# A change to a kernel

A Trainium2 kernel in raw Bass. Each change is traced through the code before it is run; then its result is given, and at the end why.

## The inputs

From the reference program:

~~~python
D_MODEL = 1024
BATCH = 1
SEQ = 512
DEPTH = 2
HEAD_DIM = 64
ROPE_THETA = 10000.0
NORM_EPS = 1e-6
BLOCK = 128
A_HEADS = 6
IDX_HEADS = 8
IDX_DIM = 64
TOPK_MAX = 256
B_GROUPS = ((128, 1), (512, 4), (2048, 16))
B_HEADS_PER_GROUP = 4
B_HEADS = B_HEADS_PER_GROUP * len(B_GROUPS)
C_HEADS = 8
C_KV_HEADS = 2
C_WINDOW = 128
N_BRANCHES = 3
D_FF = 4 * D_MODEL
IN_WIDTHS = (A_HEADS * HEAD_DIM, HEAD_DIM, HEAD_DIM,
             IDX_HEADS * IDX_DIM, IDX_DIM, IDX_HEADS,
             B_HEADS * HEAD_DIM, B_HEADS * HEAD_DIM, B_HEADS * HEAD_DIM,
             C_HEADS * HEAD_DIM, C_KV_HEADS * HEAD_DIM, C_KV_HEADS * HEAD_DIM,
             N_BRANCHES * D_MODEL)
IN_WIDTH = sum(IN_WIDTHS)
CTX_LEN = 256
GRID_W = 64
FOURIER_WIDTH = D_MODEL // 4
N_FOURIER_HEADS = 4
FOURIER_HEAD_DIM = FOURIER_WIDTH // N_FOURIER_HEADS
V_HEAD_DIM = 64
QK_NOPE_DIM = 64
QK_ROPE_DIM = 32
QK_HEAD_DIM = QK_NOPE_DIM + QK_ROPE_DIM
MLA_WIDTH = N_MLA_HEADS * V_HEAD_DIM
N_MOD = 6
def setup_inputs(seed=0):
    out = dict(first_inputs(seed))
    for name, value in second_inputs(seed + 1).items():
        if name != "x":
            out[name + "_2"] = value
    return out
def setup_inputs(seed=0):
    import zlib
    import numpy as np
    out = dict(_drawn_inputs(seed))
    spreads = {}
    factors = {'idx_k_norm': 3.43,
     'sinks': 8.0,
     'ctx_2': 3.958,
     'g_mix_2': 8.0,
     'b_fourier_2': 8.0,
     'g_q_a_2': 8.0,
     'g_kv_a_2': 8.0,
     'g_ffn_2': 6.681,
     'b_dw_2': 6.765,
     'g_final_2': 2.822}
    for name, (base, spread) in spreads.items():
        noise = np.random.default_rng([zlib.crc32(name.encode()), seed]).standard_normal(out[name].shape)
        drawn = base * np.exp(spread * noise) if base else spread * noise
        out[name] = __import__('jax').numpy.asarray(drawn.astype(out[name].dtype))
    for name, factor in factors.items():
        out[name] = (out[name] * factor).astype(out[name].dtype)
    return out
~~~

## The kernel

This version passes the check below. Parts that the changes do not touch are left out, as marked.

~~~python
from contextlib import ExitStack
import numpy as np
import concourse.bass as bass
from concourse import mybir
P = 128
F32 = mybir.dt.float32
F32R = mybir.dt.float32r
I32 = mybir.dt.int32
ACT = mybir.ActivationFunctionType
ALU = mybir.AluOpType
AX = mybir.AxisListType
D = 1024
KT = D // P
T = 512
# ... lines 15 to 67 left out
assert len(ADA_AT) == ADA_SLABS
# ... lines 69 to 71 left out
    at, n = {}, 0
# ... lines 73 to 98 left out
assert all(sum(qbs.count(qb) for rounds in SELECT_AT.values() for qbs in rounds) == TOPK // 8 for qb in (1, 2, 3))
# ... lines 100 to 107 left out
def shape_constants():
# ... lines 109 to 117 left out
    assert masks.shape[1] == MASKS
# ... lines 119 to 126 left out
TC = 256
TA = T + TC
# ... lines 129 to 139 left out
def tiles2(l):
    sides = 2 if l == 0 else 1
    counts = [("win", 14 if l == 0 else 9), ("four", 2 * sides), ("wout", 8 * sides + 4)]
    for c, (_, pairs, _) in enumerate(FFN_CHUNKS):
        counts += [(f"up{c}", 2 * pairs * sides), (f"down{c}", 8 * sides + (4 if c == 2 else 0))]
    base = TILE_BASE2 if l == 0 else tiles2(0)["end"]
# ... lines 146 to 149 left out
    out["end"] = base
    return out
def slab2(l, c, i=0, step=0):
    return slab_of(SLAB_BASE2 + l * SLABS2 + c, 0, 0, i, step)
# ... lines 154 to 184 left out
UNIT2 = {0: 0, 1: len(UNITS2[0])}
def blocks2(l, u):
    return 2 * (TA if UNITS2[l][u][2] == 0 else TC) // P
def fourier_banks(l, side, c):
    return (6, 7) if side == c else (4, 5) if l or side else (0, 1)
def projections(l, p):
    first = ("K", "KC", "QA", "QB") if l == p == 0 else ("QA", "K", "QB", "KC")
    return first + (("VA", "VB", "VC") if p % 2 == 0 else ()) + (("QC",) if l == 0 else ())
BY_ACT, BY_DVE, SPLIT, BY_PE = "read by ScalarE", "read by VectorE", "queries split", "made by TensorE"
VALUES = {"VA": (0, 1), "VB": (2, 3), "VC": (4, 5)}
PLACES = [(0, "mid"), (0, "end"), (1, "end"), (2, "mid"), (2, "end"), (3, "mid"), (3, "end"), (4, "mid")]
def project_at(l, p, n, place_):
    if p >= PAIRS2 or (n, place_) not in PLACES[:len(projections(l, p))]:
        return None
    return PLACES.index((n, place_))
def works(engine, l, p):
    if engine == BY_PE:
        return projections(l, p)
    if engine == BY_ACT:
        return "K", "KC", "VC"
    if engine == SPLIT:
        return () if p == 0 else ("QA", "QB" if l else "QC")
    return ("QA", "QB", "QC", "VA", "VB") + (("K", "KC") if p else ())
def values_of(buf, p, name):
    first, last = VALUES[name]
    return buf[:, first:last + 1, (p % 4) * 2 * VH:((p % 4) + 2) * 2 * VH]
def projected_by(engine, l, p, n):
    pairs_ = [(m, i, None) for m in range(l + 1) for i in range(PAIRS2 if m < l else p)] + [(l, p, n)]
    return sum(name in works(engine, m, i)
               for m, i, upto in pairs_ if i < PAIRS2 for name in projections(m, i)[:upto])
def projected2(l, p, n=0):
    return projected_by(BY_PE, l, p, n)
def turn_ring_2():
    at, copied, chunk, counts = {}, [], {}, {"ACT": 0, "DVE": 0}
    def place_(key, engine):
        at[key] = len(copied)
        counts[engine] += 1
        copied.append((engine, counts[engine]))
    for l in range(DEPTH):
        for u in range(len(UNITS2[l]) + 1):
            if u < len(UNITS2[l]):
                for c in range(blocks2(l, u) // 4):
                    chunk[l, u, c] = len(chunk)
                    place_(("T", l, u, c), "ACT" if c else "DVE")
    return at, copied, chunk
RING2, COPIED2, CHUNK2 = turn_ring_2()
C2 = {}
_at = 0
for _name, _n in (("b_ada", 2 * 96), ("g_mix", 32), ("g_ffn", 32), ("g_final", 8), ("b_f", 4), ("g_q", 6),
                  ("g_kv", 2), ("w_dw", 2 * 3 * 44), ("b_dw", 2 * 44)):
    C2[_name] = _at
    _at += _n
SMALL2 = _at
def shape_constants_2():
    n_freq = RH // 4
    inv = (np.float32(10000.0) ** (-np.arange(n_freq, dtype=np.float32) / np.float32(n_freq))).astype(np.float32)
    t = np.arange(T)
    rows, cols = (t // 64).astype(np.float32), (t % 64).astype(np.float32)
    ang = np.concatenate([rows[:, None] * inv, cols[:, None] * inv], axis=1).astype(np.float32)
    cos, sin = np.cos(ang.astype(np.float64)).T, np.sin(ang.astype(np.float64)).T
    table = np.zeros((P, T))
    table[64:96] = np.concatenate([cos, cos])
    table[96:128] = np.concatenate([-sin, sin])
    table = table.astype(np.float32)
    ropes = np.concatenate([table, np.ones((P, TC), np.float32)], axis=1)
    ropes[0:64], ropes[96:P, T:] = 1.0, 0.0
    def dft(n, reps=1):
        a = 2.0 * np.pi * ((np.arange(n)[:, None] * np.arange(n)[None, :]) % n) / n
        return np.cos(a), np.sin(a)
    c64, s64 = dft(64)
    two = lambda a: np.kron(np.eye(2), a)
    chan = np.concatenate([two(c64), two(s64)], axis=1).astype(np.float32)
    pos = []
    for n in (T, TC):
        c, s_ = dft(n)
        scale = 1.0 / np.sqrt(n * 64.0)
        both = np.stack([c * scale, -s_ * scale], axis=1)
        pos.append(both.reshape(n // P, P, 2, n).transpose(1, 0, 2, 3).reshape(P, -1).astype(np.float32))
    return {"c_ropes": ropes, "c_dft": np.concatenate([chan, *pos], axis=1)}
class Names:
# ... lines 265 to 270 stand in the diff
    return l * per_layer + c + i * step, c % 2, l * (per_layer // 2) + c // 2 + i * (step // 2)
def two_stacks(nc, io, out):
    m, s = Names(), Names()
    with ExitStack() as ctx:
        at = 16512
        m.hT, at = place(nc, at, "hT", [P, KT, T])
# ... lines 277 to 284 stand in the diff
        m.mods, at = place(nc, at, "mods", [P, DEPTH, 6 * KT * 2])
        region = at = beside_weights(at)
        m.cosT, at = place(nc, region, "cosT", [P, T])
        m.sinT, at = place(nc, at, "sinT", [P, T])
        m.masks, at = place(nc, at, "masks", [P, MASKS])
        a_area = at = beside_weights(at)
        m.AQ, at = place(nc, at, "AQ", [P, 3, T])
        m.AK, at = place(nc, at, "AK", [P, T])
        iq_area = at
        m.IQ, at = place(nc, at, "IQ", [P, 4, T])
        ik_area = at
        m.IK, at = place(nc, at, "IK", [P, T])
        m.VC, at = place(nc, at, "VC", [P, QB, 2 * HD])
        m.VA, at = place(nc, at, "VA", [P, QB, HD])
        m.IW, at = place(nc, at, "IW", [P, QB, IDX_HEADS])
        cq_area = at
        m.CQ, at = place(nc, at, "CQ", [P, 4, T])
        m.CK, at = place(nc, at, "CK", [P, T])
        ma_area = at
        m.MA, at = place(nc, at, "MA", [P, 1152])
        m.ikraw, _ = place(nc, ma_area, "ikraw", [P, T])
        m.iknorm, _ = place(nc, ma_area + 2048, "iknorm", [P, T])
        m.OC, _ = place(nc, iq_area, "OC", [P, 4, T])
        m.OB, _ = place(nc, ik_area, "OB", [P, 2, T])
        m.OA, _ = place(nc, cq_area, "OA", [P, 3, T])
        m.mh, _ = place(nc, a_area, "mh", [P, KT, T], F32R)
        m.ml, _ = place(nc, a_area + 16384, "ml", [P, KT, T], F32R)
        b_area = at = beside_weights(at)
        assert a_area + 32768 <= b_area
        m.BQK, at = place(nc, at, "BQK", [P, 12, T])
# ... lines 315 to 323 stand in the diff
        m.Rs, at = place(nc, at, "Rs", [P, 2, P])
        m.den, at = place(nc, at, "den", [P, 8])
        m.top8, at = place(nc, at, "top8", [P, 3, 8])
        m.cs, at = place(nc, at, "cs", [P, KT, 64])
        m.rstd, at = place(nc, at, "rstd", [P, T])
        m.rtok, at = place(nc, at, "rtok", [P, QB])
        m.warm, at = place(nc, at, "warm", [P, 1])
        assert at <= 229376, at
        m.R, _ = place(nc, work, "R", [P, 2, T])
        m.xs, _ = place(nc, work + 4096, "xs", [P, 2, T])
        m.xc, _ = place(nc, work + 8192, "xc", [P, T])
        m.sg, _ = place(nc, work, "sg", [P, 6, T])
        m.mt, _ = place(nc, work + 12288, "mt", [P, 2, T])
        m.mtmp, _ = place(nc, work + 16384, "mtmp", [P, T])
        m.ur, _ = place(nc, work, "ur", [P, 2, T])
        m.us, _ = place(nc, work + 4096, "us", [P, 2, T])
        m.sq, _ = place(nc, work + 10240, "sq", [P, 2, T])
        m.vT, _ = place(nc, work + 10240, "vT", [P, 2, T])
        m.cosR, _ = place(nc, work + 14336, "cosR", [P, T])
        m.sinR, _ = place(nc, work + 16384, "sinR", [P, T])
        m.gsum, _ = place(nc, work + 14336, "gsum", [P, T])
        m.gsq, _ = place(nc, work + 16384, "gsq", [P, T])
        m.rik, _ = place(nc, work + 18432, "rik", [P, T])
        m.posi, _ = place(nc, work, "posi", [P, P], I32)
        m.ang, _ = place(nc, work + 512, "ang", [P, P])
        m.turns, _ = place(nc, work + 1024, "turns", [P, 2, P])
        m.red, _ = place(nc, work + 2048, "red", [P, 2, P])
        m.tab, _ = place(nc, work + 18432, "tab", [P, 2, P])
        m.cT, at = place(nc, region, "cT", [P, KT, TC])
        m.xch, at = place(nc, at + 64, "xch", [P, KT, TC], F32R)
        v_area = at - 4 * KT * TC
        m.V4, _ = place(nc, v_area, "V4", [P, 6, 2 * HG * VH])
        m.csq, _ = place(nc, at, "csq", [P, KT, TC])
        m.xcl, at = place(nc, at, "xcl", [P, KT, TC], F32R)
        m.sm2, at = place(nc, at, "sm2", [P, SMALL2])
        m.mod, at = place(nc, at, "mod", [P, DEPTH, 6, KT, 2])
        m.G, at = place(nc, at, "G", [P, DEPTH, 2, KT, 2])
        m.gG, at = place(nc, at, "gG", [P, KT])
        m.g2, at = place(nc, at, "g2", [P, KT])
        m.ropes, at = place(nc, at, "ropes", [P, TA])
        base2 = at = beside_weights(at)
        m.fT, at = place(nc, at, "fT", [P, 2, TA])
        assert at <= b_area
        m.crstd, _ = place(nc, base2, "crstd", [P, TC])
        m.cxn, _ = place(nc, base2 + 1024, "cxn", [P, 2, TC])
        o_area = at
        m.OT2, at = place(nc, at, "OT2", [P, PAIRS2, TA])
        m.cqr, _ = place(nc, o_area, "cqr", [P, 3, TA])
        m.ckvr, _ = place(nc, o_area + 9216, "ckvr", [P, TA])
        m.krr, _ = place(nc, o_area + 12288, "krr", [P, 2, TA])
        m.f2h, _ = place(nc, o_area, "f2h", [P, 2, TA], F32R)
        m.f2l, _ = place(nc, o_area + 6144, "f2l", [P, 2, TA], F32R)
        c_area = at
        m.cqh, at = place(nc, at, "cqh", [P, 3, TA], F32R)
        m.cql, at = place(nc, at, "cql", [P, 3, TA], F32R)
        m.ckvh, at = place(nc, at, "ckvh", [P, TA], F32R)
        m.ckvl, at = place(nc, at, "ckvl", [P, TA], F32R)
        m.dft, _ = place(nc, c_area, "dft", [P, 2 * P + QB * 2 * T + 2 * 2 * TC])
        w2_area = at
        m.S2, at = place(nc, at, "S2", [P, 4, TA])
        m.PT2, at = place(nc, at, "PT2", [P, 5, 4 * P])
        m.Rs2, at = place(nc, at, "Rs2", [P, 2, P])
        m.none, at = place(nc, at, "none", [P, 1])
        qs0, at = place(nc, at, "qs0", [P, T])
        ko1_area = at
        ko1, at = place(nc, at, "ko1", [P, TA])
        m.den2, at = place(nc, at, "den2", [P, 8])
        m.rden2, at = place(nc, at, "rden2", [P, 8])
        m.nmax2, at = place(nc, at, "nmax2", [P, 4])
        m.r1, at = place(nc, at, "r1", [P, T])
        qol1, _ = place(nc, at - 4 * T, "qol1", [P, T], F32R)
        m.roots, at = place(nc, at, "roots", [P, 4, QB])
        m.both, at = place(nc, at, "both", [P, 3, QB])
        m.warm2, at = place(nc, at, "warm2", [P, 1])
        assert at <= 229344, at
        m.AB, _ = place(nc, w2_area, "AB", [P, QB, 2, 2 * P])
        m.f2, _ = place(nc, w2_area + 8192, "f2", [P, 2, T])
        m.fw, _ = place(nc, w2_area + 15360, "fw", [P, 2, T // 2 + 1])
        x_area = 16512 + 4 * (KT * T + 6 * SLAB)
        m.Qw, _ = place(nc, x_area, "Qw", [P, TA])
        m.Kw, _ = place(nc, x_area + 4 * 4 * TA, "Kw", [P, TA])
        m.Qh, at = place(nc, x_area, "Qh", [P, 2, TA], F32R)
        m.Ql, at = place(nc, at, "Ql", [P, 2, TA], F32R)
        m.Kh, at = place(nc, at, "Kh", [P, 2, TA], F32R)
        m.Kl, at = place(nc, at, "Kl", [P, 2, TA], F32R)
        m.Qoh, _ = place(nc, at, "Qoh", [P, 2, TA], F32R)
        m.Qo, at = place(nc, at, "Qo", [P, 2, TA])
        qs1, at = place(nc, at, "qs1", [P, T])
        assert at <= x_area + 8 * KT * T
        m.qs = qs0, qs1
        ko0_area = v_area + 4 * 6 * 2 * HG * VH
        ko0, _ = place(nc, ko0_area, "ko0", [P, TA])
        m.Ko = ko0, ko1
        m.Koh = [place(nc, area, f"koh{i}", [P, TA], F32R)[0] for i, area in enumerate((ko0_area, ko1_area))]
# ... lines 418 to 425 stand in the diff
        m.cv, at = place(nc, at, "cv", [P, T])
# ... lines 427 to 437 stand in the diff
        inv, sign = m.sm1[:, 74:75], m.cst[:, 257:258]
        def sem(name):
            return ctx.enter_context(nc.semaphore(name))
        s.consts_in, s.pos_in = sem("consts_in"), sem("pos_in")
        s.h_in, s.out_done = [sem(f"h_in{i}") for i in range(KT // 2)], sem("out_done")
        s.hi_ready, s.lo_ready = sem("hi_ready"), sem("lo_ready")
        s.acc_ready = sem("acc_ready")
        s.acc_free = sem("acc_free")
        s.gate_free = sem("gate_free")
        s.swap_ready, s.rope_done = sem("swap_ready"), sem("rope_done")
        s.sq_ready, s.sq_used = sem("sq_ready"), sem("sq_used")
        s.var_ready, s.std_ready = sem("var_ready"), sem("std_ready")
        s.xn_ready, s.xh_ready = sem("xn_ready"), sem("xh_ready")
        s.x_ready = sem("x_ready")
        s.rstd_ready, s.rtok_done = sem("rstd_ready"), sem("rtok_done")
        s.gain_in = sem("gain_in")
        s.sig_ready = sem("sig_ready")
        s.ik_sq, s.ik_stat = sem("ik_sq"), sem("ik_stat")
        s.ik_var, s.ik_std = sem("ik_var"), sem("ik_std")
        s.ik_norm = sem("ik_norm")
        s.idx_done = sem("idx_done")
        s.l_done, s.l_free = sem("l_done"), sem("l_free")
        s.max_ready, s.exp_ready = sem("max_ready"), sem("exp_ready")
        s.t_done, s.t_copied = sem("t_done"), sem("t_copied")
        s.pv_done = sem("pv_done")
        s.rden_ready, s.o_ready = sem("rden_ready"), sem("o_ready")
        s.oh_ready, s.ol_ready = sem("oh_ready"), sem("ol_ready")
        s.mt_ready, s.mh_ready, s.m_ready = sem("mt_ready"), sem("mh_ready"), sem("m_ready")
        s.relu_ready = sem("relu_ready")
        s.uh_ready = sem("uh_ready")
        s.angles, s.tables, s.spread = sem("angles"), sem("tables"), sem("spread")
        s.mods_ready = sem("mods_ready")
        s.ada_done, s.rows_copied = sem("ada_done"), sem("rows_copied")
        s.rs_done, s.rs_copied = sem("rs_done"), sem("rs_copied")
        s.cs_clear, s.cs_ready = sem("cs_clear"), sem("cs_ready")
        s.vt_ready = sem("vt_ready")
        s.vb_turned, s.vb_copied = sem("vb_turned"), sem("vb_copied")
        s.masks_in = sem("masks_in")
        s.r_ready, s.r_used = sem("r_ready"), sem("r_used")
        s.h_squared = sem("h_squared")
        s.sm2_in, s.ctx_in = sem("sm2_in"), sem("ctx_in")
        s.dft_in = sem("dft_in")
        s.mod_ready = sem("mod_ready")
        s.kr_ready = sem("kr_ready")
        s.p2_done, s.p2_dve, s.p2_act = sem("p2_done"), sem("p2_dve"), sem("p2_act")
        s.q_hi, s.q_lo, s.kr_hi, s.kr_lo = sem("q_hi"), sem("q_lo"), sem("kr_hi"), sem("kr_lo")
        s.l2_done = sem("l2_done")
        s.max2_ready, s.exp2_ready = sem("max2_ready"), sem("exp2_ready")
        s.t2_done, s.r2_done, s.r2_copied = sem("t2_done"), sem("r2_done"), sem("r2_copied")
        s.t2_dve, s.t2_act, s.pv2_done = sem("t2_dve"), sem("t2_act"), sem("pv2_done")
        s.rden2_ready, s.o2_ready = sem("rden2_ready"), sem("o2_ready")
        s.oth_ready, s.mixed = sem("oth_ready"), sem("mixed")
        s.ab_done, s.ab_copied = sem("ab_done"), sem("ab_copied")
        s.f2_done, s.f2_copied = sem("f2_done"), sem("f2_copied")
        s.f2h_ready = sem("f2h_ready")
        s.f2_split, s.f2_sum = sem("f2_split"), sem("f2_sum")
        s.mid_ready, s.silu_ready = sem("mid_ready"), sem("silu_ready")
        s.gu_ready, s.gh_ready = sem("gu_ready"), sem("gh_ready")
        s.gl_ready = sem("gl_ready")
        s.final_ready = sem("final_ready")
        s.n_sum, s.n_used = sem("n_sum"), sem("n_used")
        s.n_var, s.n_std = sem("n_var"), sem("n_std")
        s.n_xn, s.n_xh, s.n_x = sem("n_xn"), sem("n_xh"), sem("n_x")
        s.n_inv, s.n_spread, s.r1_ready = sem("n_inv"), sem("n_spread"), sem("r1_ready")
        s.part_sq = sem("part_sq")
        s.first_in, s.first_hi, s.first_lo = sem("first_in"), sem("first_hi"), sem("first_lo")
        s.loaded = [ctx.enter_context(nc.semaphore(f"loaded{i}")) for i in range(2)]
        s.held = ctx.enter_context(nc.semaphore("held"))
        block = ctx.enter_context(nc.Block())
        def scores(u, par):
            return m.S4[:, 2 * (u % 2) + par, :]
        def out_of(j):
            return m.OA[:, j, :] if j < 3 else m.OB[:, j - 3, :] if j < 5 else m.OC[:, j - 5, :]
        def roots_of(name):
            return m.crstd[:, :] if name == "mix0c" else m.roots[:, NORMS2[name][0] % 4, 0:span_of(name)[0] // P]
        def rstd_of(name):
            return m.crstd[:, :] if name == "mix0c" else ps[4 + NORMS2[name][0] % 4][:, 0:span_of(name)[0]]
        def query(l, p, odd):
            slot = p % 2
            if odd:
# ... lines 518 to 568 left out
        def _(pe):
# ... lines 570 to 599 left out
            def tokens_tile(bank, slot, block_, col, n):
                slab_rest()
                for k in range(KT):
                    x_hi, x_lo = (x[:, k, block_ * P:(block_ + 1) * P] for x in (m.xh, m.xl))
# ... lines 604 to 614 left out
            def logits(l, step):
                u = max(v for v in range(N_UNITS) if STEP0[v] <= step)
                br, qb, i = UNITS[u]
                residue = slice(qb * P, (qb + 1) * P)
                if l or step >= 2:
                    pe.wait_ge(s.l_free, 2 * (l * STEPS1 + step - 1))
                if br == "C" and qb < 2:
                    pe.wait_ge(s.rope_done, l * ROPES1 + RP_C + 1 + i + 1 + 2)
                if br == "B":
                    for g in (1, 2):
                        q, k = m.BQK[:, 2 * g + i, residue], m.BQK[:, 6 + 2 * g + i, residue]
                        for par in range(2):
                            half = slice(HD * par, HD * (par + 1))
                            pe.matmul(ps[2 * (step % 2) + par][:, (g + 1) * P:(g + 2) * P], q[half, :], k[half, :],
                                      start=True, stop=True)
                    q = m.BQK[:, i, residue]
                    for j in range(QB):
                        rows, k0 = slice(32 * j, 32 * j + 32), max(j - 1, 0) * P
                        for par in range(2):
                            half = slice(HD * par, HD * (par + 1))
                            mm = pe.matmul(ps[2 * (step % 2) + par][rows, 0:2 * P], q[half, rows],
# ... lines 636 to 643 left out
                for par in range(2):
                    half = slice(HD * par, HD * (par + 1))
                    pe.matmul(ps[2 * (step % 2) + par][:, 0:n], q[half, :], k[half, :], start=True, stop=True
# ... lines 647 to 720 left out
            def first_gate(l, part):
# ... lines 722 to 726 left out
                if part < 2:
                    for k in range(4 * part, 4 * part + 4):
                        w = m.whi[:, slot, k * 256:k * 256 + P]
                        pe.matmul(out, w, m.xh[:, k, :], start=k == 0, stop=False)
                        pe.matmul(out, w, m.xl[:, k, :], start=False, stop=False)
                    return
                slab_rest()
                for k in range(KT):
                    last = pe.matmul(out, m.wlo[:, slot, k * 256:k * 256 + P], m.xh[:, k, :], start=False,
# ... lines 736 to 781 left out
            for l in range(DEPTH):
# ... lines 783 to 787 left out
                def first_tile():
# ... lines 789 to 791 left out
                    for k in range(KT):
# ... lines 793 to 796 left out
                        pe.matmul(out, w(m.whi, k), m.xh[:, k, :], start=k == 0, stop=False)
                        pe.matmul(out, w(m.whi, k), m.xl[:, k, :], start=False, stop=False)
                        if k >= half:
                            pe.matmul(out, w(m.wlo, k - half), m.xh[:, k - half, :], start=False, stop=False)
                    pe.wait_ge(s.lo_ready, 3)
                    for k in range(half, KT):
                        last = pe.matmul(out, w(m.wlo, k), m.xh[:, k, :], start=False, stop=k == KT - 1)
                    return last
                v = FR_A
                for sl in range(5):
                    if l or sl:
                        slab_split(slab0 + SL_A + sl)
                    for t in range(1 if sl == 4 else 2):
# ... lines 810 to 813 left out
                        else:
                            done(columns_tile(v % 4, (SL_A + sl) % 2, range(KT), t * P, m.xh, m.xl, late=late))
# ... lines 816 to 828 left out
                for t in range(12):
# ... lines 830 to 832 left out
                    done(columns_tile((FR_B + t) % 4, (SL_B + t // 2) % 2, range(KT), (t % 2) * P, m.xh, m.xl))
# ... lines 834 to 859 left out
                for t in range(8):
# ... lines 861 to 867 left out
                    else:
                        done(columns_tile(v % 4, (SL_BV + sl) % 2, range(KT), (t % 2) * P, m.xh, m.xl))
# ... lines 870 to 873 left out
                for t, sl, col in ((0, 0, 0), (1, 1, 0), (2, 2, 0), (3, 2, P), (4, 3, 0), (5, 3, P)):
# ... lines 875 to 883 left out
                    done(columns_tile(c_bank(t), (SL_C + sl) % 2, range(KT), col, m.xh, m.xl))
# ... lines 885 to 891 left out
                for jp in range(2):
                    for half in range(2):
                        for g in range(3):
# ... lines 895 to 898 left out
                            for t in range(1 if begun else 0, 2):
                                u = 6 * half + 2 * g + t
                                pe.wait_ge(s.gate_free, l * 24 + 12 * jp + u + 1)
                                done(columns_tile(GATE_BANKS[u % 4], c % 2, range(KT), t * P, m.xh, m.xl))
# ... lines 903 to 929 left out
                def up(q, i):
                    for sl in range(2):
                        slab_split(slab0 + SL_MLP + 8 * q + 2 * i + sl)
                        for t in range(2):
# ... lines 934 to 937 left out
                            done(columns_tile(v % 4, (SL_MLP + sl) % 2, range(KT), t * P, m.xh, m.xl, late=late))
                            if first:
                                norm_sums(l * NORMS1 + 1)
                def down(q):
                    with pe.Fori(0, 2) as i:
                        for sl in range(2):
# ... lines 944 to 946 left out
                            for t in range(2):
                                v = FR_MLP + 8 + 2 * sl + t
                                bank_free(v + 16 * q + 4 * i)
                                done(columns_tile(v % 4, (SL_MLP + sl) % 2, range(KT), t * P, m.uh, m.ul,
# ... lines 951 to 971 left out
            def columns2(bank, slot, kts, col, step, rh, rl, n, k0=0, late=(), **part):
                return products(ps[bank][:, 0:n], kts, late, lambda w, k: w[:, slot, k * step + col:k * step + col + P],
# ... lines 974 to 991 left out
            def half_tiles(tiles, slot, part, name=None, between=None):
                _, side, n, c0 = part
                o = 0 if side else c0
                rh, rl = (m.xch, m.xcl) if side else (m.xh, m.xl)
# ... lines 996 to 1029 left out
            def x_of(side):
                return ((lambda k: m.xch[:, k, :], lambda k: m.xcl[:, k, :]) if side else
                        (lambda k: m.xh[:, k, :], lambda k: m.xl[:, k, :]))
            for l in range(DEPTH):
                tl = tiles2(l)
                lat_con = pieces(l)
                def slabw(c, i=0, step=0):
                    number, slot, _ = slab2(l, c, i, step)
# ... lines 1038 to 1215 left out
                for u in range(len(units) + 1):
                    p, n = divmod(u, len(SIDES2[l]))
                    here = {place_: project_at(l, p + 1, n, place_) for place_ in ("mid", "end")}
# ... lines 1219 to 1233 left out
                    if here["end"] is not None:
                        project(p + 1, here["end"])
# ... lines 1236 to 1290 left out
                for at, (col, side, n, c0, part) in enumerate(order):
# ... lines 1292 to 1295 left out
                    rh, rl = (m.xch, m.xcl) if side else (m.xh, m.xl)
# ... lines 1297 to 1299 left out
                for c, (_, pairs, first) in enumerate(FFN_CHUNKS):
# ... lines 1301 to 1321 left out
                    def down(at, kts, **part_of):
                        g, side, n, c0, _ = order[at]
                        gh, gl = (m.gch, m.gcl) if side else (m.gh, m.gl)
                        at_ = 0 if side else c0
                        return columns2((tl[f"down{c}"] + at) % 4, slot, kts, (g % 2) * P, 256,
                                        lambda k: gh[:, k, at_:at_ + n], lambda k: gl[:, k, at_:at_ + n], n, **part_of)
# ... lines 1328 to 1354 left out
        def _(act):
# ... lines 1356 to 1372 left out
            def head(k, gain):
                act.activation(m.xh[:, k, :], m.hT[:, k, :], ACT.Copy, scale=m.sm1[:, gain + k:gain + k + 1]
# ... lines 1375 to 1421 left out
            def heads2(name, ks):
                (number, k0, kt), (n, c0) = NORMS2[name], span_of(name)
                l, side = int(name[-2]) if name[-1] in "ab" else int(name[-2]), int(c0 == T)
                for k in ks:
                    act.wait_ge(s.n_xn, k0 + k + 1)
                    src = m.cxn[:, (k0 + k) % 2, :] if name == "mix0c" else m.xn2[:, (k0 + k) % 2, 0:n]
                    if kt == KT:
                        dst = m.xch[:, k, :] if side else m.xh[:, k, c0:c0 + n]
# ... lines 1430 to 1455 left out
            for l in range(DEPTH):
                tile0, rope0, free0 = l * TILES1, l * ROPES1, l * FREES1
                def next_split(c, tiles, i=0, step=0):
                    split(*slab_of(c + 2, l, SLABS1, i, step), tile0 + tiles)
# ... lines 1460 to 1570 left out
                for q in range(4):
                    with act.Fori(0, 2) as i:
                        for sl in range(2):
                            for t in range(2):
                                n = l * 32 + 8 * q + 4 * i + 2 * sl + t
                                act.wait_ge(s.relu_ready, n + 1)
                                act.activation(m.uh[:, bass.ds(4 * i + 2 * sl + t, 1), :].rearrange("p a n -> p (a n)"),
# ... lines 1578 to 1592 left out
            def x_dst(side):
                return (lambda k: m.xch[:, k, :]) if side else (lambda k: m.xh[:, k, :])
            act.sem_inc(s.ab_copied, 2)
            for l in range(DEPTH):
# ... lines 1597 to 1599 left out
                def next2(c, tiles, i=0, step=0):
                    if l == DEPTH - 1 and isinstance(i, int) and c + 2 >= SLABS2:
                        return
                    split(*slab2(l, c + 2, i, step), tiles)
# ... lines 1604 to 1725 left out
                for u in range(len(units) + 1):
                    p, n = divmod(u, len(SIDES2[l]))
                    here = {place_: project_at(l, p + 1, n, place_) for place_ in ("mid", "end")}
# ... lines 1729 to 1740 left out
                    if here["end"] is not None:
                        projected(p + 1, here["end"])
# ... lines 1743 to 1791 left out
                for c, (pair0, pairs, first) in enumerate(FFN_CHUNKS):
                    with act.Fori(0, pairs // 2) as i:
                        for side, n, c0 in lat_con:
                            for sl in range(2):
# ... lines 1796 to 1813 left out
                                act.activation((m.gch if side else m.gh)[:, bass.ds(u, 1), :].rearrange("p a n -> p (a n)"),
# ... lines 1815 to 1824 left out
        def _(dve):
# ... lines 1826 to 1868 left out
            def tail(n, k, gain):
                dve.wait_ge(s.xh_ready, n * KT + k + 1)
                STT(m.xl[:, k, :], m.hT[:, k, :], m.sm1[:, gain + k:gain + k + 1], m.xh[:, k, :].bitcast(F32),
# ... lines 1872 to 1883 left out
            def normed_input(name):
# ... lines 1885 to 1889 left out
                if kt == KT:
# ... lines 1891 to 1894 left out
                    a, b = (m.xch, m.xcl) if side else (m.xh, m.xl)
# ... lines 1896 to 1969 left out
            def maxima(l, u):
# ... lines 1971 to 1985 left out
                step, n = STEP0[u], key_ranges(br, qb)[0][1]
# ... lines 1987 to 1993 left out
                dve.wait_ge(s.l_done, 2 * (l * STEPS1 + step + 1))
                for par in range(2):
                    into, logit = scores(u, par)[:, 0:n], ps[2 * (step % 2) + par][:, 0:n]
# ... lines 1997 to 2098 left out
            for l in range(DEPTH):
# ... lines 2100 to 2103 left out
                def next_split(c, i=0, step=0):
                    split(slab0 + c + 2 + i * step, c % 2)
# ... lines 2106 to 2262 left out
                for q in range(4):
                    with dve.Fori(0, 2) as i:
                        for sl in range(2):
                            for t in range(2):
# ... lines 2267 to 2275 left out
                                TT(col(m.ul, k), m.us[:, t, :], col(m.uh, k).bitcast(F32), ALU.subtract
# ... lines 2277 to 2302 left out
            def x_pair(side):
                a, b = (m.xch, m.xcl) if side else (m.xh, m.xl)
                return (lambda k: a[:, k, :]), (lambda k: b[:, k, :])
            nc.vector.memset(m.none[:, :], 0.0)
            for l in range(DEPTH):
# ... lines 2308 to 2310 left out
                def next2(c, i=0, step=0):
                    if l == DEPTH - 1 and isinstance(i, int) and c + 2 >= SLABS2:
                        return
                    split(*slab2(l, c + 2, i, step)[:2])
                def ready(tile):
                    dve.wait_ge(s.acc_ready, tile + 1)
                def evict(t, c, side):
# ... lines 2318 to 2331 left out
                    else:
                        nc.vector.tensor_copy(m.krr[96:P, 0, T:TA], bank[64:96, 0:n])
                        nc.vector.tensor_copy(m.krr[64:96, 0, T:TA], bank[64:96, 0:n]).then_inc(s.acc_free, 1)
# ... lines 2335 to 2428 left out
                def projected(p, n):
# ... lines 2430 to 2437 left out
                    if name[0] == "Q":
                        whole = m.qs[projected_by(SPLIT, l, p, n) % 2]
                        if name == "QC":
                            TT(query(l, p, 1)[0][:, T:TA], bank[:, TC:2 * TC], m.ropes[:, T:TA], ALU.mult)
                            to = whole[:, 0:TC] if p else query(l, p, 0)[0][:, T:TA]
                            ins = TT(to, bank[:, 0:TC], m.ropes[:, T:TA], ALU.mult)
# ... lines 2444 to 2518 left out
                for u in range(len(units) + 1):
                    p, n = divmod(u, len(SIDES2[l]))
                    here = {place_: project_at(l, p + 1, n, place_) for place_ in ("mid", "end")}
# ... lines 2522 to 2545 left out
                    if here["end"] is not None:
                        projected(p + 1, here["end"])
# ... lines 2548 to 2640 left out
                for c, (pair0, pairs, first) in enumerate(FFN_CHUNKS):
                    with dve.Fori(0, pairs // 2) as i:
                        for side, n, c0 in lat_con:
                            for sl in range(2):
# ... lines 2645 to 2662 left out
                                gh, gl = (m.gch, m.gcl) if side else (m.gh, m.gl)
                                TT(gl[:, bass.ds(u, 1), :].rearrange("p a n -> p (a n)"), m.gu[:, 0:n],
                                   gh[:, bass.ds(u, 1), :].rearrange("p a n -> p (a n)").bitcast(F32),
# ... lines 2666 to 2740 left out
        for pair0, pairs, _ in FFN_CHUNKS:
# ... lines 2742 to 2747 left out
def _arrays_2(ctx, b_ada, g_mix, b_fourier, g_q_a, g_kv_a, g_ffn, w_dw, b_dw, g_final):
# ... lines 2749 to 2755 left out
    assert small.shape[1] == SMALL2
    return {"small_2": small, "ctx_t": _features(ctx[0]), **shape_constants_2()}
def kernel(**inputs):
# ... lines 2759 to 2769 left out
    assert len(slabs) == SLABS_ALL
# ... lines 2771 to 2779 left out
~~~

## The check

Each version is built for the chip and then run in the instruction-level simulator with its race detector on. The run must end, and the outputs must be finite and agree with the reference within bounds. A version can fail by a data race, a semaphore race, a deadlock, NaN or inf, wrong values, a read of memory that it has not written, or a refusal by the build. The simulator fills memory that was never written with NaN and refuses most reads of bytes that still belong to an earlier tile.

## Change 1, to the kernel above

~~~diff
--- before.py
+++ after.py
@@ -265,6 +265,9 @@
     pass
 def place(nc, at, name, shape, dt=F32):
     return nc.alloc_sbuf_tensor_at(name, shape, dt, offset=at), (at + 4 * int(np.prod(shape[1:])) + 31) // 32 * 32
+def staggered(nc, at, name, n, step):
+    tile, end = place(nc, at, name, [P, KT, n + step], F32R)
+    return tile[:, :, 0:n], end
 def beside_weights(at):
     return at + (-at + 16512) % 512
 def slab_of(c, l=0, per_layer=0, i=0, step=0):
@@ -277,8 +280,8 @@
         m.wst, at = place(nc, at, "wst", [P, 2, SLAB])
         m.whi, at = place(nc, at, "whi", [P, 2, SLAB], F32R)
         m.wlo, at = place(nc, at, "wlo", [P, 2, SLAB], F32R)
-        m.xh, at = place(nc, at, "xh", [P, KT, T], F32R)
-        m.xl, at = place(nc, at, "xl", [P, KT, T], F32R)
+        m.xh, at = staggered(nc, at, "xh", T, 4)
+        m.xl, at = staggered(nc, at, "xl", T, 4)
         m.cst, at = place(nc, at, "cst", [P, 258 + 2 * GATHER])
         m.sm1, at = place(nc, at, "sm1", [P, 75])
         m.nsink, m.rden, m.nmax = m.sm1[:, 42:58], m.sm1[:, 58:66], m.sm1[:, 66:70]
@@ -315,9 +318,10 @@
         m.VB, at = place(nc, at, "VB", [P, QB, 12 * HD])
         m.oh, _ = place(nc, b_area, "oh", [P, 9, T], F32R)
         m.ol, _ = place(nc, b_area + 18432, "ol", [P, 9, T], F32R)
-        m.uh, _ = place(nc, b_area, "uh", [P, KT, T], F32R)
-        m.ul, _ = place(nc, b_area + 16384, "ul", [P, KT, T], F32R)
+        m.uh, u_end = staggered(nc, b_area, "uh", T, 16)
+        m.ul, u_end = staggered(nc, u_end, "ul", T, 16)
         work = at
+        assert u_end <= work
         m.S4, at = place(nc, at, "S4", [P, 4, 4 * P])
         m.PT, at = place(nc, at, "PT", [P, 5, 4 * P])
         m.rows, at = place(nc, at, "rows", [P, 256])
@@ -418,8 +422,9 @@
         m.Kol, at = place(nc, region, "Kol", [P, 2, TA], F32R)
         qol0, _ = place(nc, at, "qol0", [P, T], F32R)
         m.Qol = qol0, qol1
-        m.gh, at = place(nc, base2, "gh", [P, KT, T], F32R)
-        m.gl, at = place(nc, at, "gl", [P, KT, T], F32R)
+        m.gh, at = staggered(nc, base2, "gh", T, 2)
+        m.gl, at = staggered(nc, beside_weights(at), "gl", T, 2)
+        at = beside_weights(at)
         m.gch, at = place(nc, at + 64, "gch", [P, KT, TC], F32R)
         m.gcl, at = place(nc, at, "gcl", [P, KT, TC], F32R)
         m.cg, at = place(nc, at, "cg", [P, T])
@@ -427,11 +432,10 @@
         m.sgl, at = place(nc, at, "sgl", [P, T])
         m.gu, at = place(nc, at, "gu", [P, T])
         assert at <= 229344, at
-        n_area = w2_area + 64
+        n_area = w2_area + 64 + 1024
         m.sq2, _ = place(nc, n_area, "sq2", [P, 2, T])
         m.sum2, _ = place(nc, w2_area + 12288, "sum2", [P, TA])
         m.xn2, _ = place(nc, n_area + 4096, "xn2", [P, 2, T])
-        m.rstd2, _ = place(nc, n_area + 8192, "rstd2", [P, TA])
         psum = ctx.enter_context(nc.psum_tensor("psum", [P, 8 * 512], F32))
         ps = [psum[:, 512 * b:512 * (b + 1)] for b in range(8)]
         ident, ones = m.cst[:, 0:P], m.cst[:, P:2 * P]
~~~

### Trace

1. The hunks in order.
 - Hunk 1 adds `staggered`. It allocates `[P, KT, n + step]` in F32R and returns the AP `tile[:, :, 0:n]` plus the end address.
 - Hunk 2 gives `xh` and `xl` rows of 516 words, so everything placed after them may move.
 - Hunk 3 gives `uh` and `ul` rows of 528 words, puts `ul` at `u_end`, and asserts `u_end <= work`.
 - Hunk 4 gives `gh` and `gl` rows of 514 words, with a 512-byte rounding after each.
 - Hunk 5 moves `n_area` (`sq2`, `xn2`) by 1024 bytes and removes `rstd2`. No semaphore, PSUM bank or instruction changes.

2. Is the returned AP usable where a tensor stood? Uses such as `m.xh[:, k, :]`, `x[:, k, block_ * P:(block_ + 1) * P]` and `gh[:, k, at_:at_ + n]` index three dims. Existing names such as `m.nsink = m.sm1[:, 42:58]` already are APs. Only the k stride changes; each operand still has step 1 over at most 512 elements, starts on a 4-byte boundary, and takes its partitions from dim 0. Every reader and writer goes through the same name, so both see the same stride.

3. Does a flattening view break? `m.uh[:, bass.ds(4 * i + 2 * sl + t, 1), :].rearrange("p a n -> p (a n)")` merges a dim of count 1, stride 528, with a dim of count 512, stride 1. The same holds for `m.gh[:, bass.ds(u, 1), :]` with stride 514. With a count of 1 the merged pattern is still 512 contiguous elements. The printed lines show no flattening of two or more k rows. The Trainium skill does not say how the library tests a merge; this is a residual risk.

4. Hunk 2 in bytes. `x_area` takes SLAB words per slab slot; the tile indexing gives SLAB = 8 * 256 = 2048. `hT` starts at 16512 and takes 16384; the six slab buffers take 49152, so `xh` starts at 82048. Each of `xh` and `xl` is now 8 * 516 * 4 = 16512, so `xl` ends at 115072 instead of 114816. `x_area` still evaluates to 82048. `Qh, Ql, Kh, Kl, Qo` take 5 * 6144 and `qs1` 2048, in all 32768; they stay inside the 33024 bytes of `xh` and `xl`.

5. Where does `region` land? After `xl` come `cst` (1032 + 8 * GATHER, rounded to 32), `sm1` 320 and `mods` 768. `beside_weights` then rounds to 128 modulo 512. The old `xl` end, 114816, is itself 128 modulo 512. With `cst` at least 1056, the old offset is at least 2144 and rounds to at least 2560, giving a region of at least 117376.

6. The second stack's total from `region`. `cT` 8192, gap 64, `xch` and `xcl` 16384, `sm2` 628 words = 2528 rounded, `mod` 768, `G` 256, `gG` and `g2` 64, `ropes` 3072: 31328, rounded to 31744 for `base2`. `fT` is 6144. The `o_area` overlays (`krr` ends at 12288 + 6144) suggest PAIRS2 = 6, so `OT2` is 18432. The `c_area` set is 24576. Thus `w2_area = base2 + 49152`. From `S2` to `warm2` the sum is 12288 + 10240 + 1024 + 32 + 2048 + 3072 + 96 + 2048 + 64 + 64 + 32 = 31008. The end is `region + 111904`.

7. Is that within 229344? The old code passes, so the old region was at most 117440, hence exactly 117376, ending at 229280. A move of 512 would break the assert. The new region stays at 117376 only if 115072 + `cst` + 1088 <= 117376, that is `cst` <= 1216, or GATHER <= 23. GATHER's value is left out. A value of 16 gives 1184 and a sum of 117344, which fits by 32 bytes; a value of 32 would not fit. The small stagger of 4 for `xh`, against 16 for `uh`, is consistent with such a tight margin but does not prove it. This is the main open risk, and it would be a build refusal.

8. The first stack, if `region` stays. Everything from `region` through `b_area` keeps its address. `uh` takes 8 * 528 * 4 = 16896 and `ul` the same, so `u_end = b_area + 33792`. `BQK` 24576 and `VB` 4 * 768 * 4 = 12288 put `work` at `b_area + 36864`. The new assert holds with 3072 spare, and `ur`, `us` from `work` on are not touched. The first stack's own end does not move.

9. Hunk 4. `gh` takes 16448 and rounds to 16896; `gl` ends at `base2 + 33344`, rounded to 33792. With the gap of 64, `gch` and `gcl` end at `base2 + 50240`, that is `w2_area + 1088`. `cg, cv, sgl, gu` end at `w2_area + 9280`, or 207552 for `region` 117376, far below 229344. The four slots of `gh` rows stay separate: row 7 covers words 3598 to 4109 of 4112.

10. Hunk 5: does `sq2` cut into a buffer that is being read? `n_area` is now `w2_area + 1088`, exactly the end of `gcl`; formerly it was `w2_area + 64`, exactly the former end. So `sq2` still lies over `cg` and `cv`, and `xn2` over `sgl` and `gu`. Products that still read `gcl` while squares are formed therefore share no byte with them. Against the first stack, `ul` ends 1024 higher and `sq2` starts 1024 higher, so that gap is also unchanged.

11. `xn2` now covers `w2_area + 5184` to 9280. Does it meet `sum2` at 12288? No. It overlaps `f2` (8192 to 12288) by 1088 bytes instead of 64, and touches `S2` slot 3 (from 9216) by 64 bytes. `f2` is made from products of the normed inputs, so its writer is downstream of every `xn2` reader of that norm. The FFN norm needs the output projection, which needs every attention unit and hence every read of `S2`. The exact waits are left out; that the order holds in both directions is likely.

12. `rstd2` would have run to `w2_area + 12352`, into `sum2`. It is removed. `rstd_of` returns `m.crstd` or `ps[4 + ...]`, and no printed line reads `m.rstd2`. A use in left-out code would stop the build, but the visible accessor points to a dead name.

13. Uninitialised padding: would any access read the 4, 16 or 2 extra words per row? The AP ends at `0:n`, and the printed operands slice inside 512. Nothing reads the padding through these names.

14. Weighing. The offsets move together: `gcl` with `n_area`, and `ul` with `sq2`. The riskiest new access is `sq2` beside `gcl`, closed by `n_area = w2_area + 64 + 1024`. The first fault that could be met is the space assert of step 7, then a refused merge in step 3. Neither is shown by the printed lines, and the step sizes look chosen to fit. The forecast is a pass, with a build refusal as the main alternative.

Verdict before the run: it passes the check (chance of passing: 80 in 100).

### Result

The version passed the check. It also gave the right result on a Trainium2 chip.

## Why change 1 passed

A near version failed with a data race:

~~~text
RaceCondition: Single-core race (core 0)
WRITE(cv_175) without proper synchronization with prior op READ(xn2_180) which is DVE instruction #2197, but this WRITE is only synchronized with DVE instructions through #2196.
[cut]
~~~

From that version to this one:

~~~diff
--- before.py
+++ after.py
@@ -433,9 +433,8 @@
         m.gu, at = place(nc, at, "gu", [P, T])
         assert at <= 229344, at
-        n_area = w2_area + 64
+        n_area = w2_area + 64 + 1024
         m.sq2, _ = place(nc, n_area, "sq2", [P, 2, T])
         m.sum2, _ = place(nc, w2_area + 12288, "sum2", [P, TA])
         m.xn2, _ = place(nc, n_area + 4096, "xn2", [P, 2, T])
-        m.rstd2, _ = place(nc, n_area + 8192, "rstd2", [P, TA])
         psum = ctx.enter_context(nc.psum_tensor("psum", [P, 8 * 512], F32))
         ps = [psum[:, 512 * b:512 * (b + 1)] for b in range(8)]
~~~

The easiest thing to break was the overlay of the norm scratch on the FFN scratch. Padding `gh` and `gl` and rounding twice moves the end of `gcl` from `w2_area + 64` to `w2_area + 1088`. So `cg` fills 1088 to 3136, `cv` 3136 to 5184, `sgl` 5184 to 7232 and `gu` 7232 to 9280.

`n_area = w2_area + 64 + 1024` moves the norm scratch equally. `sq2` (1088 to 5184) again covers just `cg` and `cv`, and `xn2` (5184 to 9280) just `sgl` and `gu`.

The near version kept `n_area = w2_area + 64`. Its `xn2` began at 4160, so slot 0 shared 4160 to 5184 with `cv`. The message names that pair: a write of `cv` ordered with DVE only through #2196, while DVE #2197 reads `xn2`. That the read is of slot 0 follows from the byte ranges. The rule, from the message, is that the overwriting access must be ordered after the last reader. Restoring the offset takes `cv` off `xn2`; the FFN waits themselves are left out.

The near `sq2` also covered the last 1024 bytes of `gcl`; no message reports that overlap. The removed `rstd2` has no printed reader.

The trace in hindsight. The forecast was right. Step 10 decided it: it placed `sq2` over `cg` and `cv`, and `xn2` over `sgl` and `gu`, as before. It drew only the `gcl` conclusion, and step 14 called `sq2` beside `gcl` the riskiest access; the pair that raced was `cv` with `xn2`, guarded by the same line.

Step 9 is false in "The four slots of gh rows": KT is 8, so there are eight rows, and row 7 ends at word 4109 as stated.

Step 7 rested on the unseen GATHER and steps 6 and 7 on an inferred PAIRS2; step 11 rested on left-out waits. The pass settles that the build accepts the space and the merged views of step 3, and that the run met no race from step 11's overlaps.

To carry over. When padding moves buffers that a later phase's scratch overlays at a hand-written offset, recompute which buffer each scratch slot covers, since the existing waits may order only the old pairs.
